# A change to a kernel

A Trainium2 kernel in raw Bass. Each change is traced through the code before it is run; then its result is given, and at the end why.

## The inputs

From the reference program:

~~~python
D_MODEL = 2048
BATCH = 1
SEQ = 256
DEPTH = 1
GRID_W = 64
CTX_LEN = 256
EPS = 1e-6
F32 = jnp.float32
SSD_D_INNER = 2048
SSD_HEADDIM = 64
SSD_HEADS = SSD_D_INNER // SSD_HEADDIM
SSD_GROUPS = 4
SSD_STATE = 128
SSD_CHUNK = 128
SSD_CONV = 5
SSD_GN = SSD_GROUPS * SSD_STATE
SSD_XBC = SSD_D_INNER + 2 * SSD_GN
HY_WIDTH = 2048
HY_ORDER = 2
HY_SHORT = 3
HY_EMB = 33
HY_BANDS = (HY_EMB - 1) // 2
HY_FILTER_HIDDEN = 64
HY_DECAY_TARGET = 1e-2
HY_FAST_DECAY_PCT = 0.3
HY_SLOW_DECAY_PCT = 1.5
N_BRANCH = 2
COL_Z = 0
COL_XBC = COL_Z + SSD_D_INNER
COL_DT = COL_XBC + SSD_XBC
COL_HY = COL_DT + 2 * SSD_HEADS
COL_GATE = COL_HY + (HY_ORDER + 1) * HY_WIDTH
IN_COLS = COL_GATE + N_BRANCH * D_MODEL
MOE_GROUPS = 4
MOE_PER_GROUP = 4
MOE_EXPERTS = MOE_GROUPS * MOE_PER_GROUP
MOE_HIDDEN = 512
MOE_TOPK = 2
kernel_name = 'hybrid_ssd_hyena_hmoe_dit_block'
~~~

The reference program's inputs, by name, type and shape:

~~~text
x: float32 [1, 256, 2048]
c: float32 [1, 2048]
ctx: float32 [1, 256, 2048]
c_ctx: float32 [2048]
ada_w: float32 [1, 2048, 12288]
ada_b: float32 [1, 12288]
norm1_g: float32 [1, 2048]
w_in: float32 [1, 2048, 15424]
ssd_conv_w: float32 [1, 5, 3072]
ssd_conv_b: float32 [1, 3072]
ssd_dt_bias: float32 [1, 2, 32]
ssd_a_log: float32 [1, 2, 32]
ssd_d: float32 [1, 32]
ssd_norm_g: float32 [1, 2048]
w_ssd_out: float32 [1, 2048, 2048]
hy_conv_w: float32 [1, 3, 6144]
hy_conv_b: float32 [1, 6144]
hy_f_w1: float32 [1, 33, 64]
hy_f_b1: float32 [1, 64]
hy_f_freq1: float32 [1, 64]
hy_f_w2: float32 [1, 64, 64]
hy_f_b2: float32 [1, 64]
hy_f_freq2: float32 [1, 64]
hy_f_w3: float32 [1, 64, 8192]
hy_bias: float32 [1, 2, 2048]
w_hy_out: float32 [1, 2048, 2048]
gate_b: float32 [1, 4096]
w_o: float32 [1, 2048, 2048]
norm2_g: float32 [1, 2048]
moe_w_rg: float32 [1, 2048, 4]
moe_b_rg: float32 [1, 4]
moe_w_re: float32 [1, 2048, 16]
moe_b_re: float32 [1, 16]
moe_w_gate: float32 [1, 16, 2048, 512]
moe_w_up: float32 [1, 16, 2048, 512]
moe_w_down: float32 [1, 16, 512, 2048]
final_g: float32 [2048]
~~~

## The kernel

This version passes the check below. Parts that the changes do not touch are left out, as marked.

~~~python
import math
from contextlib import ExitStack
import numpy as np
import concourse.bass as bass
from concourse import mybir
F32 = mybir.dt.float32
F32R = mybir.dt.float32r
ACT = mybir.ActivationFunctionType
ALU = mybir.AluOpType
AX_X = mybir.AxisListType.X
ds = bass.ds
P = 128
D = 2048
L = 256
KT = D // P
TT = L // P
GRID_W = 64
ROWS = L // GRID_W
EPS = 1e-6
HEADS, HDIM, GROUPS, STATE, CONV = 32, 64, 4, 128, 5
GH = HEADS // GROUPS
GC = GH * HDIM
XBC = D + 2 * GROUPS * STATE
# ... lines 24 to 29 left out
FILT, EMB = 64, 33
# ... lines 31 to 33 left out
RAW, HL = 8, 4
# ... lines 35 to 39 left out
VEC_ROWS = [("c", KT), ("c_ctx", KT), ("norm1_g", KT), ("ssd_conv_w", CONV * XBC // P), ("ssd_conv_b", XBC // P),
            ("hy_conv_w", HY_SHORT * 3 * KT), ("hy_conv_b", 3 * KT), ("gate_b", 2 * KT),
            ("ssd_norm_g", KT), ("ada_b", 2 * KT)]
VEC_AT, _n = {}, 0
for _name, _rows in VEC_ROWS:
    VEC_AT[_name] = _n
    _n += _rows
VEC_N = _n
VEC_SLOTS = -(-VEC_N // P)
def shape_constants():
    p, f = np.meshgrid(np.arange(P), np.arange(P), indexing="ij")
    tri = np.stack([p == f, p <= f, p >= f, p > f, p < f, p >= 0]).astype(np.float32)
# ... lines 52 to 54 left out
    feats = np.concatenate([t[:, None], np.cos(bands * w), -np.sin(bands * w)], axis=-1)
# ... lines 56 to 62 left out
    feats = np.concatenate([feats[order[n]] for n in (0, 2, 1, 3)])
# ... lines 64 to 68 left out
    at = L / 2 - 0.5 - n
# ... lines 70 to 81 left out
class Steps:
    def __init__(self, sem):
        self.sem, self.base, self.i, self.per, self.local = sem, 0, None, 0, 0
    def inc(self, ins):
        ins.then_inc(self.sem, 1)
        self.local += 1
        return self.at()
    def at(self, back=0):
        n = self.base + self.local - back
        return n if self.i is None else self.i * self.per + n
    def own(self, eng, ins):
        eng.wait_ge(self.sem, self.inc(ins))
# ... lines 94 to 98 left out
class Box:
    pass
def wview(w):
    return w.rearrange("(kt p) n -> p kt n", p=P)
class Stream:
    def __init__(self, k, sem):
        self.k, self.done = k, 0
        self.full = [sem(f"raw_full{s}") for s in range(RAW)]
        self.w_used, self.hi_ready, self.lo_ready = sem("w_used"), sem("hi_ready"), sem("lo_ready")
        self.base = 0
    def slot(self, j, a):
        return self.k.raw[:, j % RAW, :].rearrange("p (a n) -> p a n", a=a)
    def hi(self, j, a):
        return self.k.w_hi[:, j % HL, :].rearrange("p (a n) -> p a n", a=a)
    def lo(self, j, a):
        return self.k.w_lo[:, j % HL, :].rearrange("p (a n) -> p a n", a=a)
    def load(self, sp, j, src):
        sp.dma_start(self.slot(j, src.shape[1]), src).then_inc(self.full[j % RAW], 16)
    def wait_full(self, eng, i, per, j):
        eng.wait_ge(self.full[j % RAW], i * (16 * per // RAW) + 16 * (self.done // RAW + j // RAW + 1))
    def feed(self, sp, iters, per, src, used, following):
        base = self.base if used is self.lo_ready else 0
        def one(i, last):
            for j in range(per):
                if last and j + RAW >= per and following is None:
                    continue
                sp.wait_ge(used, i * per + (j + 1 + base))
# ... lines 126 to 135 left out
    def split_hi(self, act, i, per, j):
        self.wait_full(act, i, per, j)
        act.wait_ge(self.w_used, i * per + (j + 1 + self.base))
        act.activation(self.k.w_hi[:, j % HL, :], self.k.raw[:, j % RAW, :], ACT.Copy).then_inc(self.hi_ready, 1)
    def split_lo(self, dve, i, per, j):
        dve.wait_ge(self.hi_ready, i * per + (j + 1 + self.base))
        dve.tensor_tensor(self.k.w_lo[:, j % HL, :], self.k.raw[:, j % RAW, :],
                          self.k.w_hi[:, j % HL, :].bitcast(F32), ALU.subtract).then_inc(self.lo_ready, 1)
# ... lines 144 to 147 left out
def build(nc, io, consts):
    ctx = ExitStack()
    with ctx:
# ... lines 151 to 153 left out
        def place(name, shape, dt=F32, at=None):
            size = -(-4 * int(np.prod(shape[1:])) // 32) * 32
            where = addr[0] if at is None else at
            t = nc.alloc_sbuf_tensor_at(name, list(shape), dt, offset=where)
            assert where + size <= end, (name, where + size - end)
            if at is None:
                addr[0] += size
            k.where[name] = (where, where + size)
            return t
        def after(name):
            return k.where[name][1]
        def sem(name):
            return ctx.enter_context(nc.semaphore(name))
        def sems(phase, *names):
            return [sem(f"{phase}_{n}") for n in names]
        k.where = {}
        k.pool_turn = sem("pool_turn")
        k.own = Steps(sem("dve_own"))
        k.psum = [ctx.enter_context(nc.psum_tensor(f"bank{b}", [P, 512], F32)) for b in range(8)]
        k.raw = place("raw", [P, RAW, SUB])
        k.w_hi = place("w_hi", [P, HL, SUB], F32R)
        k.w_lo = place("w_lo", [P, HL, SUB], F32R)
        h_both = place("h", [P, 2, 2, KT, L], F32R)
        k.h_hi, k.h_lo = h_both[:, 0], h_both[:, 1]
# ... lines 178 to 180 left out
        k.tri = place("tri", [P, 6, P])
        k.ident, k.upper, k.lower, k.below, k.above, k.ones = (k.tri[:, n, :] for n in range(6))
        k.vcol = place("vcol", [P, VEC_SLOTS * P])
        k.modc = place("modc", [P, 2, KT, 2])
        k.cpad = place("cpad", [P, KT, 32])
        k.small = place("small", [P, 64])
        k.hmid = place("hmid", [P, L])
        free = addr[0]
        st = Stream(k, sem)
        def vec(name, tile, of=None):
# ... lines 191 to 194 left out
        def ada_src(i, j):
            return ada_w[:, j // 2:j // 2 + 1, ds(i * D + (j % 2) * SUB, SUB)]
        def ada_strips(pe, bank, j, w):
            kt = j // 2
            for n in range(2):
                strip = 2 * (j % 2) + n
                mm = pe.matmul(bank[32 * strip:32 * strip + 32, :], k.cpad[:, kt, :], w[:, 0, n * 512:(n + 1) * 512],
                               start=(kt == 0), stop=(kt == KT - 1))
            return mm
# ... lines 204 to 209 left out
        def xbc_src(i, j):
            return col_src(w_in, COL_XBC, 512, i, j)
        def z_src(i, j):
            return row_src(w_in, 0, GC, i, j)
# ... lines 214 to 414 stand in the diff
        wdt = place("wdt", [P, KT, 2 * HEADS], at=after("xbc_act"))
        pad = place("p2_pad", [P, 2, XPAD + CPAD], at=after("wdt"))
# ... lines 417 to 420 left out
        assert after("p2_acc") <= k.where["p3_dt"][0]
        halves = place("p2_halves", [P, 64], at=after("p3_bc"))
# ... lines 423 to 438 stand in the diff
                sp.dma_start(bc[:, 2:4, :], io["ssd_a_log"].rearrange("a b h -> a (b h)")[0]
                             .partition_broadcast(P).rearrange("p (b h) -> p b h", b=2)).then_inc(s.bc, 16)
                sp.dma_start(bc[:, 4, :], io["ssd_d"][0].partition_broadcast(P)).then_inc(s.bc, 16)
# ... lines 442 to 452 stand in the diff
                    for kt in range(KT):
                        pe.matmul(k.psum[5][:], wdt_s[:, kt, :], k.h_hi[:, :, kt, :], start=(kt == 0), stop=False)
                        mm = pe.matmul(k.psum[5][:], wdt_s[:, kt, :], k.h_lo[:, :, kt, :], start=False,
                                       stop=(kt == KT - 1))
                    mm.then_inc(s.dt_mm, 1)
                def step_tokens():
# ... lines 459 to 464 left out
                def decay_sums():
# ... lines 466 to 483 left out
                    whole = k.psum[7][:, 256:320].rearrange("p (d h) -> p d h", d=2)
                    for d, (first, second) in enumerate(((3, 2), (2, 3))):
# ... lines 486 to 497 stand in the diff
                                w = (st.hi(j, 4)[:, kk, c * P:(c + 1) * P], st.lo(j, 4)[:, kk, c * P:(c + 1) * P])
                                h = ((k.h_hi[:, :, kt, :], k.h_lo[:, :, kt, :]) if both else
# ... lines 500 to 506 stand in the diff
                    pe.wait_ge(s.tok_copied, i * 4 + 2 * p + 2)
                    for c in range(2):
                        for t in range(4):
                            tr = pe.transpose(k.psum[4 + 2 * p + c][:, t * P:(t + 1) * P],
# ... lines 511 to 520 stand in the diff
                pe.wait_ge(s.exps, 1)
                with pe.Fori(1, 5) as i:
                    body(i)
# ... lines 524 to 529 stand in the diff
                def copy_out(i, p, both):
                    act.wait_ge(st.w_used, i * 8 + 4 * p + 4 + HL + st.base)
                    act.wait_ge(s.conved, i * 4 + 2 * p + 2)
                    for c in range(2):
                        x = pad[:, c, 0:XPAD].rearrange("p (r n) -> p r n", r=ROWS)[:, :, 2:2 + GRID_W]
                        ins = act.activation(x, k.psum[2 * p + c][:, 0:L].rearrange("p (r n) -> p r n", r=ROWS),
                                             ACT.Copy)
                        if both:
                            ins = act.activation(pad[:, c, XPAD + 2:XPAD + 2 + L], k.psum[2 * p + c][:, L:2 * L],
                                                 ACT.Copy)
                        ins.then_inc(s.padded, 1)
                def silu(i, p, both):
# ... lines 542 to 551 left out
                def step_highs():
                    act.wait_ge(s.wdt, 16)
                    act.activation(wdt_s[:, :, 0:64], wdt[:], ACT.Copy).then_inc(s.dt_hi, 1)
                def softplus():
                    act.wait_ge(s.bc, 48)
                    act.activation(bc[:, 2:4, :], bc[:, 2:4, :], ACT.Exp).then_inc(s.act, 1)
                    act.wait_ge(s.soft, 1)
                    act.activation(u4[:, 1, :], dtr[:].rearrange("p t n -> p (t n)"), ACT.Abs).then_inc(s.act, 1)
                    act.wait_ge(s.act, 2)
                    act.activation(u4[:, 1, :], u4[:, 1, :], ACT.Exp, scale=-1.0).then_inc(s.act, 1)
                    act.wait_ge(s.soft, 2)
                    act.activation(u4[:, 2, :], u4[:, 3, :], ACT.Ln).then_inc(s.act, 1)
                def decay_exps():
                    act.wait_ge(s.rest, 1)
# ... lines 566 to 594 stand in the diff
                silu(5, 0, False)
                copy_out(5, 1, False)
# ... lines 597 to 602 stand in the diff
                def conv(i, p, both):
                    dve.wait_ge(s.padded, i * 4 + 2 * p + 6)
                    dve.wait_ge(s.silud, i * 4 + 2 * p + 2)
                    n = CH_XC if both else CH_X
                    tile = i * 4 + 2 * p
                    def w(base, c):
                        return k.vcol[:, ds(tile + (base + c), 1)]
                    for c in range(2):
                        own.inc(dve.tensor_scalar(acc[:, c, 0:n], pad[:, c, 0:n], w(VEC_AT["ssd_conv_w"], c),
                                                  w(VEC_AT["ssd_conv_b"], c), ALU.mult, ALU.add))
                    for tap in range(1, CONV):
                        for c in range(2):
                            dve.wait_ge(own.sem, own.at(1))
# ... lines 616 to 620 left out
                    dve.wait_ge(own.sem, own.at())
                    dve.sem_inc(s.conved, 2)
                def tokens(i, p):
                    for c in range(2):
                        dve.wait_ge(s.turned, i * 4 + 2 * p + c + 5)
                        dve.tensor_copy(k.xb[:, :, ds(i * 512 + (2 * p + c) * P, P)],
                                        k.psum[4 + 2 * p + c][:].rearrange("p (t n) -> p t n", t=4)
                                        ).then_inc(s.tok_copied, 1)
                def step_lows():
                    dve.wait_ge(s.dt_hi, 1)
                    dve.tensor_tensor(wdt_s[:, :, 64:P], wdt[:], wdt_s[:, :, 0:64].bitcast(F32),
                                      ALU.subtract).then_inc(s.dt_lo, 1)
                def step_copy():
                    dve.wait_ge(s.dt_mm, 1)
                    dve.tensor_copy(dtx[:], k.psum[5][:]).then_inc(s.dt_sb, 1)
                def softplus():
# ... lines 637 to 639 left out
                    flat = dt3.rearrange("p t n -> p (t n)")
# ... lines 641 to 643 left out
                    dve.sem_inc(s.soft, 1)
                    dve.wait_ge(s.act, 3)
                    own.own(dve, dve.tensor_scalar(u4[:, 3, :], u4[:, 1, :], 1.0, None, ALU.add))
                    dve.sem_inc(s.soft, 1)
# ... lines 648 to 661 left out
                    dve.sem_inc(s.dts, 1)
                def decay_rest():
# ... lines 664 to 667 left out
                        in1=u4[:, 0, 0:64].unsqueeze(1).to_broadcast([P, 2, 64]), op0=ALU.mult, op1=ALU.add))
# ... lines 669 to 700 stand in the diff
        k.y = place("y", [P, TT, D], at=ch)
# ... lines 702 to 706 left out
        hi0, lo0 = k.where["w_hi"][0], k.where["w_lo"][0]
# ... lines 708 to 721 left out
        (s.ada_used, s.ada_row, s.ada_dma, s.ada_sum, s.ada_free, s.staged, s.cb, s.xw, s.states, s.hin, s.yoff, s.spans, s.spans_b,
         s.between, s.dec, s.mix, s.ydiag, s.ydone) = sems(
            "p3", "ada_used", "ada_row", "ada_dma", "ada_sum", "ada_free", "staged", "cb", "xw", "states", "hin", "yoff", "spans",
            "spans_b", "between", "dec", "mix", "ydiag", "ydone")
        ada_b = io["ada_b"][0:1, 2 * D:]
        ada_rows = nc.dram_tensor("ada_rows", (1, 4 * D), F32, kind="Internal").ap()
        k.ada_rows = ada_rows[0]
        with nc.Block() as block:
            @block.sync
            def _(sp):
                st.feed(sp, GROUPS, 32, lambda i, j: ada_src(i + 2, j), s.ada_used, lambda j: z_src(0, j))
            @block.gpsimd
            def _(pool):
                pool.memset(brow[:], 0.0).then_inc(s.ada_sum, 1)
                pool.wait_ge(s.ada_sum, 1)
                pool.sem_inc(s.ada_free, 1)
                with pool.Fori(0, GROUPS) as g:
# ... lines 739 to 744 left out
                    pool.sem_inc(k.pool_turn, 1)
# ... lines 746 to 748 left out
                    pool.sem_inc(s.ada_free, 1)
            @block.tensor
            def _(pe):
                with pe.Fori(0, GROUPS) as g:
                    def ada(part):
                        if part == 0:
                            pe.wait_ge(s.ada_row, g + 1)
                        for j in range(4 * part, 4 * part + 4):
                            st.wait_full(pe, g, 32, j)
                            ada_strips(pe, k.psum[0], j, st.slot(j, 1)).then_inc(s.ada_used, 1)
# ... lines 759 to 779 left out
                    def between(z):
# ... lines 781 to 788 left out
                        mm.then_inc(s.between, 1)
# ... lines 790 to 811 left out
            def _(act):
                act.sem_inc(s.ada_row, 1)
                with act.Fori(0, GROUPS) as g:
                    act.wait_ge(s.ydone, g + 1)
                    act.activation(bgt[:], k.xbc_act[:, ds(g, 1), 0:L].rearrange("p a n -> p (a n)"), ACT.Copy)
                    act.activation(cgt[:], k.ct[:, ds(g, 1), :].rearrange("p a n -> p (a n)"),
                                   ACT.Copy).then_inc(s.staged, 1)
                    def spans_b(z):
                        if z >= 2:
                            act.wait_ge(s.between, g * 4 + z - 1)
                        for h in range(4):
                            col = 4 * (z % 2) + h + HEADS
                            ins = act.activation(spans[z % 2][:, 1, h, :], k.above, ACT.Copy,
                                                 scale=adr[:, z // 2, ds(g * GH + col, 1)])
# ... lines 826 to 844 left out
            def _(dve):
# ... lines 846 to 936 left out
        (z.gate, z.yz, z.sq, z.ms, z.root, z.scaled, z.turned, z.full, z.hi, z.lo, z.sig, z.kept, z.kept0) = sems(
            "p4", "gate", "yz", "sq", "ms", "root", "scaled", "turned", "full", "hi", "lo", "sig", "kept", "kept0")
        def gate_out_src(half, w_out):
            def src(i, j):
# ... lines 941 to 995 left out
            def _(sp):
                st.feed(sp, 1, 192, branch_src, st.lo_ready, lambda j: hyo_src(0, j))
# ... lines 998 to 1509 left out
        LIGHT = MG - 1
# ... lines 1511 to 1518 left out
        pick = place("pick", [P, TT, LIGHT * P], at=gt1_at)
# ... lines 1520 to 1532 left out
        first = nc.alloc_sbuf_tensor_at("first", [P, MG], mybir.dt.int32, offset=after("halves8"))
# ... lines 1534 to 1548 left out
        (s.gated, s.merged, s.in_b, s.in_c, s.in_g, s.hi9, s.lo9, s.read, s.xd) = sems(
            "p7", "gated", "merged", "in_b", "in_c", "in_g", "hi9", "lo9", "read", "xd")
# ... lines 1551 to 1925 left out
                def silu(e):
                    act.wait_ge(st.w_used, gate_slab(e, 7) + 1 + HL + st.base)
                    if e:
                        act.wait_ge(s.hidt, e)
                    for t in range(tiles_of(e)):
                        ins = act.activation(sg[:, t, :], k.psum[t][:], ACT.Copy if little(e) else ACT.Silu)
                    ins.then_inc(s.silud, 1)
# ... lines 1933 to 2347 left out
    arrays, io, consts = {}, {}, {}
# ... lines 2349 to 2353 left out
        io[name] = nc.dram_tensor("in_" + name, a.shape, F32, kind="ExternalInput").ap()
    for name, a in shape_constants().items():
        arrays["table_" + name] = a
        consts[name] = nc.dram_tensor("table_" + name, a.shape, F32, kind="ExternalInput").ap()
# ... lines 2358 to 2361 left out
~~~

## The check

Each version is built for the chip and then run in the instruction-level simulator with its race detector on. The run must end, and the outputs must be finite and agree with the reference within bounds. A version can fail by a data race, a semaphore race, a deadlock, NaN or inf, wrong values, a read of memory that it has not written, or a refusal by the build. The simulator fills memory that was never written with NaN and refuses most reads of bytes that still belong to an earlier tile.

## Change 1, to the kernel above

~~~diff
--- before.py
+++ after.py
@@ -214,201 +214,19 @@
         toks = place("p1_toks", [P, 4, D], at=free)
         mrow = place("p1_mrow", [P, 2, 512], at=after("p1_toks"))
         rows = place("p1_rows", [P, VEC_SLOTS, P], at=after("p1_mrow"))
-        junk = place("p1_junk", [P, D], at=k.where["h_lo"][0])
+        junk = place("p1_junk", [P, D], at=k.where["h_hi"][0])
         feats = place("p1_feats", [EMB, 2 * L], at=after("p1_rows"))
         fw1 = place("p1_fw1", [EMB, FILT], at=after("p1_feats"))
         fw2 = place("p1_fw2", [P, FILT], at=after("p1_fw1"))
         fvec = place("p1_fvec", [P, 4], at=after("p1_fw2"))
         farg = place("p1_farg", [P, 2, L], at=after("p1_fvec"))
         full = place("p1_full", [P, 4, 512], at=k.where["p1_toks"][0])
-        xt = place("p1_xt", [P, KT, 2 * L], at=k.where["w_hi"][0])
-        assert after("p1_xt") <= after("w_lo")
-        s = Box()
-        (s.in_rows, s.in_c, s.in_tok, s.in_small, s.colT, s.cols, s.cact, s.raw_used, s.mrow, s.mT, s.mod, s.act, s.h1mm, s.h1arg, s.hm, s.tokT, s.xt, s.fulls, s.hi, s.lo, s.norm) = sems(
+        xt = place("p1_xt", [P, 2, KT, L], at=k.where["h_lo"][0])
+        f = Box()
+        (f.in_rows, f.in_c, f.in_tok, f.in_small, f.colT, f.cols, f.cact, f.raw_used, f.mrow, f.mT, f.mod, f.act, f.h1mm, f.h1arg, f.hm, f.tokT, f.xt, f.fulls, f.hi, f.lo, f.norm) = sems(
             "p1", "in_rows", "in_c", "in_tok", "in_small", "colT", "cols", "cact", "raw_used", "mrow", "mT", "mod", "act",
             "h1mm", "h1arg", "hm", "tokT", "xt", "fulls", "hi", "lo", "norm")
         ROT = 1.5 * 2.0 ** 23
-        with nc.Block() as block:
-            @block.sync
-            def _(sp):
-                sp.dma_start(k.tri[:], consts["tri"]).then_inc(s.in_c, 16)
-                for name, n in VEC_ROWS:
-                    a = io[name][0] if io[name].ndim > 1 else io[name]
-                    flat = a if a.ndim == 1 else (
-                        a.rearrange("a n -> (a n)"))
-                    src = flat[0:n * P].rearrange("(r m) -> r m", m=P)
-                    r = 0
-                    while r < n:
-                        g = VEC_AT[name] + r
-                        m = min(n - r, P - g % P)
-                        sp.dma_start(rows[g % P:g % P + m, g // P, :], src[r:r + m, :]
-                                     ).then_inc(s.in_c if name in ("c", "c_ctx") else s.in_rows, 16)
-                        r += m
-                    if name == "c_ctx":
-                        for j in range(RAW):
-                            st.load(sp, j, ada_src(0, j))
-                st.feed(sp, 2, 32, ada_src, s.raw_used, lambda j: xbc_src(0, j))
-            n_rows_dma = sum((VEC_AT[n] + m - 1) // P - VEC_AT[n] // P + 1 for n, m in VEC_ROWS[2:])
-            @block.gpsimd
-            def _(pool):
-                pool.dma_start(toks[:, 0:TT, :], io["x"][0].rearrange("(t p) d -> p t d", p=P)).then_inc(s.in_tok, 16)
-                pool.dma_start(toks[:, TT:2 * TT, :],
-                               io["ctx"][0].rearrange("(t p) d -> p t d", p=P)).then_inc(s.in_tok, 16)
-                pool.dma_start(feats[:], consts["feats"]).then_inc(s.in_small, 16)
-                pool.dma_start(fw1[:], io["hy_f_w1"][0]).then_inc(s.in_small, 16)
-                for half in range(2):
-                    rows_ = slice(half * FILT, (half + 1) * FILT)
-                    pool.dma_start(fw2[rows_, :], io["hy_f_w2"][0]).then_inc(s.in_small, 16)
-                    for n, name in enumerate(["hy_f_b1", "hy_f_freq1", "hy_f_b2", "hy_f_freq2"]):
-                        pool.dma_start(fvec[rows_, n:n + 1],
-                                       io[name].rearrange("a m -> m a")).then_inc(s.in_small, 16)
-            @block.tensor
-            def _(pe):
-                pe.wait_ge(s.in_c, 48)
-                pe.transpose(k.psum[4][:, 0:2 * KT], rows[0:2 * KT, 0, :], k.tri[0:2 * KT, 0, 0:2 * KT]).then_inc(s.colT, 1)
-                pe.wait_ge(s.cact, 1)
-                def ada(i, slabs):
-                    for j in slabs:
-                        st.wait_full(pe, i, 32, j)
-                        ada_strips(pe, k.psum[i], j, st.slot(j, 1)).then_inc(s.raw_used, 1)
-                def columns(i):
-                    pe.wait_ge(s.mrow, i + 1)
-                    out = k.psum[7][:, i * 32:(i + 1) * 32].rearrange("p (b v n) -> p b v n", b=4, v=2)
-                    pick = k.ident.rearrange("p (n m) -> p m n", m=32)[:, 0:2, :]
-                    for b in range(4):
-                        mm = pe.matmul(out[:, b, :, :], mrow[:, i, b * P:(b + 1) * P], pick, start=True, stop=True)
-                    mm.then_inc(s.mT, 1)
-                def tokens(kt):
-                    if kt == 0:
-                        pe.wait_ge(s.norm, 4)
-                    if kt >= 2:
-                        pe.wait_ge(s.xt, kt - 1)
-                    for t in range(4):
-                        tr = pe.transpose(k.psum[2 + kt % 2][:, t * P:(t + 1) * P],
-                                          toks[:, t, kt * P:(kt + 1) * P], k.ident)
-                    tr.then_inc(s.tokT, 1)
-                ada(0, range(16))
-                pe.wait_ge(s.in_rows, 16 * n_rows_dma)
-                for g in range(VEC_SLOTS):
-                    m = min(P, VEC_N - g * P)
-                    pe.transpose(k.psum[4][:, g * P:g * P + m], rows[0:m, g, :],
-                                 k.tri[0:m, 0, 0:m]).then_inc(s.colT, 1)
-                pe.wait_ge(s.in_small, 16 * 12)
-                for half in range(2):
-                    mm = pe.matmul(k.psum[5][half * FILT:(half + 1) * FILT, 0:L], fw1[:],
-                                   feats[:, half * L:(half + 1) * L], start=True, stop=True)
-                mm.then_inc(s.h1mm, 1)
-                ada(0, range(16, 32))
-                pe.wait_ge(s.hm, 1)
-                for half in range(2):
-                    rows_ = slice(half * FILT, (half + 1) * FILT)
-                    mm = pe.matmul(k.psum[6][rows_, 0:L], fw2[rows_, :], k.hmid[rows_, :], start=True, stop=True)
-                mm.then_inc(s.h1mm, 1)
-                for kt in range(KT):
-                    ada(1, range(2 * kt, 2 * kt + 2))
-                    tokens(kt)
-                    if kt == 7:
-                        columns(0)
-                columns(1)
-            @block.scalar
-            def _(act):
-                own = Steps(s.act)
-                act.wait_ge(s.cols, 2)
-                act.activation(k.cpad[:, :, 0:2].rearrange("p kt v -> p v kt"),
-                               k.vcol[:, VEC_AT["c"]:VEC_AT["c"] + 2 * KT].rearrange("p (v kt) -> p v kt", v=2),
-                               ACT.Silu).then_inc(s.cact, 1)
-                act.wait_ge(s.in_tok, 32)
-                for t in range(4):
-                    if t:
-                        act.wait_ge(own.sem, own.at())
-                    own.inc(act.activation(junk[:], toks[:, t, :], ACT.Square,
-                                           accum_out=k.small[:, t:t + 1]))
-                act.wait_ge(s.norm, 1)
-                act.activation(k.small[:, 8:12], k.small[:, 4:8], ACT.Sqrt).then_inc(s.norm, 1)
-                act.wait_ge(s.h1arg, 1)
-                act.activation(k.hmid[:], farg[:, 0, :], ACT.Sin).then_inc(s.hm, 1)
-                act.wait_ge(s.h1arg, 2)
-                act.activation(k.hmid[:], farg[:, 0, :], ACT.Sin).then_inc(s.hm, 1)
-                for kt in range(KT):
-                    act.wait_ge(s.tokT, kt + 1)
-                    act.activation(xt[:, kt, :], k.psum[2 + kt % 2][:], ACT.Copy).then_inc(s.xt, 1)
-                act.wait_ge(s.mod, 4)
-                act.wait_ge(s.xt, KT)
-                for kt in range(KT):
-                    for v in range(2):
-                        ins = act.activation(k.h_hi[:, v, kt, :], xt[:, kt, v * L:(v + 1) * L], ACT.Identity,
-                                             bias=k.modc[:, 0, kt, v:v + 1], scale=k.modc[:, 1, kt, v:v + 1])
-                    ins.then_inc(s.hi, 1)
-            @block.vector
-            def _(dve):
-                own = k.own
-                dve.memset(k.cpad[:], 0.0).then_inc(s.cols, 1)
-                dve.wait_ge(s.colT, 1)
-                dve.tensor_copy(k.vcol[:, 0:2 * KT], k.psum[4][:, 0:2 * KT]).then_inc(s.cols, 1)
-                def mod_rows(i):
-                    dve.wait_ge(s.raw_used, i * 32 + 32)
-                    dve.tensor_copy(mrow[:, i, :], k.psum[i][:]).then_inc(s.mrow, 1)
-                def sine_argument(bank, b, freq):
-                    own.own(dve, dve.tensor_scalar(farg[:, 0, :], bank[:, 0:L], fvec[:, b:b + 1],
-                                                   fvec[:, freq:freq + 1], ALU.add, ALU.mult))
-                    own.own(dve, dve.tensor_scalar(farg[:, 1, :], farg[:, 0, :], 1.0 / (2 * math.pi), None, ALU.mult))
-                    own.own(dve, dve.tensor_scalar(farg[:, 1, :], farg[:, 1, :], ROT, None, ALU.add))
-                    own.own(dve, dve.tensor_scalar(farg[:, 1, :], farg[:, 1, :], -ROT, None, ALU.add))
-                    own.own(dve, dve.scalar_tensor_tensor(out=farg[:, 0, :], in0=farg[:, 1, :], scalar=-6.28125,
-                                                          in1=farg[:, 0, :], op0=ALU.mult, op1=ALU.add))
-                    own.own(dve, dve.scalar_tensor_tensor(out=farg[:, 0, :], in0=farg[:, 1, :],
-                                                          scalar=-(2 * math.pi - 6.28125),
-                                                          in1=farg[:, 0, :], op0=ALU.mult, op1=ALU.add))
-                    own.own(dve, dve.tensor_scalar(farg[:, 0, :], farg[:, 0, :], math.pi, -math.pi, ALU.min, ALU.max))
-                    dve.sem_inc(s.h1arg, 1)
-                dve.wait_ge(s.act, 4)
-                dve.tensor_scalar(k.small[:, 4:8], k.small[:, 0:4], 1.0 / D, EPS, ALU.mult,
-                                  ALU.add).then_inc(s.norm, 1)
-                dve.wait_ge(s.norm, 2)
-                own.own(dve, dve.reciprocal(k.small[:, 12:16], k.small[:, 8:12]))
-                for t in range(4):
-                    ins = dve.tensor_scalar(toks[:, t, :], toks[:, t, :], k.small[:, 12 + t:13 + t], None, ALU.mult)
-                    own.own(dve, ins)
-                dve.sem_inc(s.norm, 2)
-                dve.wait_ge(s.colT, 1 + VEC_SLOTS)
-                dve.wait_ge(s.cact, 1)
-                dve.tensor_copy(k.vcol[:, 0:VEC_N], k.psum[4][:, 0:VEC_N]).then_inc(s.cols, 1)
-                dve.wait_ge(s.h1mm, 1)
-                sine_argument(k.psum[5], 0, 1)
-                dve.wait_ge(s.h1mm, 2)
-                sine_argument(k.psum[6], 2, 3)
-                mod_rows(0)
-                mod_rows(1)
-                dve.wait_ge(s.mT, 2)
-                m = k.psum[7][:, 0:4 * KT].rearrange("p (h b v n) -> p h v n b", h=2, b=4, v=2)
-                bias = k.vcol[:, VEC_AT["ada_b"]:VEC_AT["ada_b"] + 2 * KT].rearrange("p (h n b) -> p h n b", h=2, b=4)
-                for v in range(2):
-                    dve.tensor_tensor(k.modc[:, :, :, v].rearrange("p h (n b) -> p h n b", b=4), m[:, :, v, :, :], bias,
-                                      ALU.add).then_inc(s.mod, 1)
-                dve.wait_ge(s.mod, 2)
-                gain = k.vcol[:, VEC_AT["norm1_g"]:VEC_AT["norm1_g"] + KT]
-                for v in range(2):
-                    dve.scalar_tensor_tensor(out=k.modc[:, 1, :, v], in0=k.modc[:, 1, :, v], scalar=1.0,
-                                             in1=gain, op0=ALU.add, op1=ALU.mult).then_inc(s.mod, 1)
-                dve.wait_ge(s.mod, 4)
-                dve.wait_ge(s.cols, 3)
-                dve.wait_ge(s.xt, KT)
-                def modulated(kt):
-                    if kt >= 4:
-                        dve.wait_ge(s.lo, kt - 3)
-                    for v in range(2):
-                        dve.tensor_scalar(full[:, kt % 4, v * L:(v + 1) * L], xt[:, kt, v * L:(v + 1) * L],
-                                          k.modc[:, 1, kt, v:v + 1], k.modc[:, 0, kt, v:v + 1],
-                                          ALU.mult, ALU.add).then_inc(s.fulls, 1)
-                modulated(0)
-                for kt in range(KT):
-                    if kt + 1 < KT:
-                        modulated(kt + 1)
-                    dve.wait_ge(s.fulls, 2 * kt + 2)
-                    dve.wait_ge(s.hi, kt + 1)
-                    dve.tensor_tensor(k.h_lo[:, :, kt, :], full[:, kt % 4, :].rearrange("p (v n) -> p v n", v=2),
-                                      k.h_hi[:, :, kt, :].bitcast(F32), ALU.subtract).then_inc(s.lo, 1)
-        st.done += 64
         k.xb = place("xb", [P, 4, XB], at=free)
         k.ct = place("ct", [P, GROUPS, L], at=after("xb"))
         k.xbc_act = place("xbc_act", [P, 4, 512], at=after("ct"))
@@ -423,16 +241,36 @@
         dtx = place("p2_dtx", [P, 512], at=k.where["wdt"][0])
         ex = place("p3_ex", [P, 8, 64], at=after("p2_dtx"))
         u4 = place("p2_u", [P, 4, 256], at=k.where["ct"][0])
-        wdt_s = place("p2_wdt_s", [P, KT, P], F32R, at=free + 4 * 512)
+        wdt_s = place("p2_wdt_s", [P, KT, P], F32R, at=free + 8192)
         s = Box()
         (s.padded, s.conved, s.silud, s.turned, s.tok_copied, s.zeroed,
          s.wdt, s.bc, s.dt_hi, s.dt_lo, s.dt_mm, s.dt_sb, s.dt_tok, s.soft, s.act, s.dts, s.sums, s.rest,
          s.exps) = sems(
             "p2", "padded", "conved", "silud", "turned", "tok_copied", "zeroed", "wdt", "bc", "dt_hi", "dt_lo", "dt_mm",
             "dt_sb", "dt_tok", "soft", "act", "dts", "sums", "rest", "exps")
+        n_rows_dma = sum((VEC_AT[n] + m - 1) // P - VEC_AT[n] // P + 1 for n, m in VEC_ROWS[2:])
         with nc.Block() as block:
             @block.sync
             def _(sp):
+                st.done = 0
+                sp.dma_start(k.tri[:], consts["tri"]).then_inc(f.in_c, 16)
+                for name, n in VEC_ROWS:
+                    a = io[name][0] if io[name].ndim > 1 else io[name]
+                    flat = a if a.ndim == 1 else (
+                        a.rearrange("a n -> (a n)"))
+                    src = flat[0:n * P].rearrange("(r m) -> r m", m=P)
+                    r = 0
+                    while r < n:
+                        g = VEC_AT[name] + r
+                        m = min(n - r, P - g % P)
+                        sp.dma_start(rows[g % P:g % P + m, g // P, :], src[r:r + m, :]
+                                     ).then_inc(f.in_c if name in ("c", "c_ctx") else f.in_rows, 16)
+                        r += m
+                    if name == "c_ctx":
+                        for j in range(RAW):
+                            st.load(sp, j, ada_src(0, j))
+                st.feed(sp, 2, 32, ada_src, f.raw_used, lambda j: xbc_src(0, j))
+                st.done = 64
                 sp.dma_start(wdt[:], w_in[:, :, COL_DT:COL_HY]).then_inc(s.wdt, 16)
                 sp.dma_start(bc[:, 0:2, :], io["ssd_dt_bias"].rearrange("a b h -> a (b h)")[0]
                              .partition_broadcast(P).rearrange("p (b h) -> p b h", b=2)).then_inc(s.bc, 16)
@@ -442,11 +280,73 @@
                 st.feed(sp, 6, 8, xbc_src, st.lo_ready, lambda j: ada_src(2, j))
             @block.gpsimd
             def _(pool):
+                st.done = 0
+                pool.dma_start(toks[:, 0:TT, :], io["x"][0].rearrange("(t p) d -> p t d", p=P)).then_inc(f.in_tok, 16)
+                pool.dma_start(toks[:, TT:2 * TT, :],
+                               io["ctx"][0].rearrange("(t p) d -> p t d", p=P)).then_inc(f.in_tok, 16)
+                pool.dma_start(feats[:], consts["feats"]).then_inc(f.in_small, 16)
+                pool.dma_start(fw1[:], io["hy_f_w1"][0]).then_inc(f.in_small, 16)
+                for half in range(2):
+                    rows_ = slice(half * FILT, (half + 1) * FILT)
+                    pool.dma_start(fw2[rows_, :], io["hy_f_w2"][0]).then_inc(f.in_small, 16)
+                    for n, name in enumerate(["hy_f_b1", "hy_f_freq1", "hy_f_b2", "hy_f_freq2"]):
+                        pool.dma_start(fvec[rows_, n:n + 1],
+                                       io[name].rearrange("a m -> m a")).then_inc(f.in_small, 16)
+                st.done = 64
                 pool.memset(pad[:], 0.0).then_inc(s.zeroed, 1)
+                pool.wait_ge(f.in_c, 48)
                 pool.tensor_tensor(halves[:], k.ident[:, 0:64], k.ident[:, 64:P], ALU.add).then_inc(s.zeroed, 1)
             @block.tensor
             def _(pe):
+                st.done = 0
                 pe.sem_inc(st.w_used, HL)
+                pe.wait_ge(f.in_c, 48)
+                pe.transpose(k.psum[4][:, 0:2 * KT], rows[0:2 * KT, 0, :], k.tri[0:2 * KT, 0, 0:2 * KT]).then_inc(f.colT, 1)
+                pe.wait_ge(f.cact, 1)
+                def ada(i, slabs):
+                    for j in slabs:
+                        st.wait_full(pe, i, 32, j)
+                        ada_strips(pe, k.psum[i], j, st.slot(j, 1)).then_inc(f.raw_used, 1)
+                def columns(i):
+                    pe.wait_ge(f.mrow, i + 1)
+                    out = k.psum[7][:, i * 32:(i + 1) * 32].rearrange("p (b v n) -> p b v n", b=4, v=2)
+                    pick = k.ident.rearrange("p (n m) -> p m n", m=32)[:, 0:2, :]
+                    for b in range(4):
+                        mm = pe.matmul(out[:, b, :, :], mrow[:, i, b * P:(b + 1) * P], pick, start=True, stop=True)
+                    mm.then_inc(f.mT, 1)
+                def tokens(kt):
+                    if kt == 0:
+                        pe.wait_ge(f.norm, 4)
+                    if kt >= 2:
+                        pe.wait_ge(f.xt, kt - 1)
+                    for t in range(4):
+                        tr = pe.transpose(k.psum[2 + kt % 2][:, t * P:(t + 1) * P],
+                                          toks[:, t, kt * P:(kt + 1) * P], k.ident)
+                    tr.then_inc(f.tokT, 1)
+                ada(0, range(16))
+                pe.wait_ge(f.in_rows, 16 * n_rows_dma)
+                for g in range(VEC_SLOTS):
+                    m = min(P, VEC_N - g * P)
+                    pe.transpose(k.psum[4][:, g * P:g * P + m], rows[0:m, g, :],
+                                 k.tri[0:m, 0, 0:m]).then_inc(f.colT, 1)
+                pe.wait_ge(f.in_small, 16 * 12)
+                for half in range(2):
+                    mm = pe.matmul(k.psum[5][half * FILT:(half + 1) * FILT, 0:L], fw1[:],
+                                   feats[:, half * L:(half + 1) * L], start=True, stop=True)
+                mm.then_inc(f.h1mm, 1)
+                ada(0, range(16, 32))
+                pe.wait_ge(f.hm, 1)
+                for half in range(2):
+                    rows_ = slice(half * FILT, (half + 1) * FILT)
+                    mm = pe.matmul(k.psum[6][rows_, 0:L], fw2[rows_, :], k.hmid[rows_, :], start=True, stop=True)
+                mm.then_inc(f.h1mm, 1)
+                for kt in range(KT):
+                    ada(1, range(2 * kt, 2 * kt + 2))
+                    tokens(kt)
+                    if kt == 7:
+                        columns(0)
+                columns(1)
+                st.done = 64
                 pe.sem_inc(s.turned, 4)
                 def steps():
                     pe.wait_ge(s.dt_lo, 1)
@@ -486,12 +386,14 @@
                         pe.matmul(whole[:, d, :], k.ones, a[:, first, d, :], start=True, stop=False)
                         mm = pe.matmul(whole[:, d, :], k.ones, a[:, second, d, :], start=False, stop=True)
                     mm.then_inc(s.sums, 1)
-                def project(i, p, both, between=()):
+                def project(i, p, both, between, first):
                     pe.wait_ge(s.padded, i * 4 + 2 * p + 2)
                     n = 512 if both else L
                     for q in range(4):
                         j = 4 * p + q
                         pe.wait_ge(st.lo_ready, i * 8 + j + 1 + st.base)
+                        if first and p == 0:
+                            pe.wait_ge(f.lo, 4 * q + 4)
                         for c in range(2):
                             for kk in range(4):
                                 kt = 4 * q + kk
@@ -500,7 +402,7 @@
                                      (k.h_hi[:, 0, kt, :], k.h_lo[:, 0, kt, :]))
                                 mm = mm3(pe, k.psum[2 * p + c][:, 0:n], w, h, kt == 0, kt == KT - 1)
                         mm.then_inc(st.w_used, 1)
-                        if q < len(between):
+                        if q in between:
                             between[q]()
                 def turn(i, p):
                     pe.wait_ge(s.silud, i * 4 + 2 * p + 4)
@@ -511,10 +413,10 @@
                                               k.xbc_act[:, 2 * p + c, t * P:(t + 1) * P], k.ident)
                         tr.then_inc(s.turned, 1)
                 def body(i, first=False, last=False):
-                    project(i, 0, not last, (steps, step_tokens) if first else ())
+                    project(i, 0, not last, {3: steps} if first else {}, first)
                     if not first:
                         turn(i - 1, 1)
-                    project(i, 1, not last, (decay_sums,) if first else ())
+                    project(i, 1, not last, {0: step_tokens, 2: decay_sums} if first else {}, first)
                     if not last:
                         turn(i, 0)
                 body(0, first=True)
@@ -524,6 +426,39 @@
                 body(5, last=True)
             @block.scalar
             def _(act):
+                st.done = 0
+                own = Steps(f.act)
+                act.wait_ge(f.cols, 2)
+                act.activation(k.cpad[:, :, 0:2].rearrange("p kt v -> p v kt"),
+                               k.vcol[:, VEC_AT["c"]:VEC_AT["c"] + 2 * KT].rearrange("p (v kt) -> p v kt", v=2),
+                               ACT.Silu).then_inc(f.cact, 1)
+                act.wait_ge(f.in_tok, 32)
+                for t in range(4):
+                    if t:
+                        act.wait_ge(own.sem, own.at())
+                    own.inc(act.activation(junk[:], toks[:, t, :], ACT.Square,
+                                           accum_out=k.small[:, t:t + 1]))
+                act.wait_ge(f.norm, 1)
+                act.activation(k.small[:, 8:12], k.small[:, 4:8], ACT.Sqrt).then_inc(f.norm, 1)
+                act.wait_ge(f.h1arg, 1)
+                act.activation(k.hmid[:], farg[:, 0, :], ACT.Sin).then_inc(f.hm, 1)
+                act.wait_ge(f.h1arg, 2)
+                act.activation(k.hmid[:], farg[:, 0, :], ACT.Sin).then_inc(f.hm, 1)
+                for kt in range(KT):
+                    act.wait_ge(f.tokT, kt + 1)
+                    act.activation(xt[:, :, kt, :], k.psum[2 + kt % 2][:].rearrange("p (v n) -> p v n", v=2),
+                                   ACT.Copy).then_inc(f.xt, 1)
+                act.wait_ge(f.mod, 4)
+                act.wait_ge(f.xt, KT)
+                for kt in range(KT):
+                    for v in range(2):
+                        ins = act.activation(k.h_hi[:, v, kt, :], xt[:, v, kt, :], ACT.Identity,
+                                             bias=k.modc[:, 0, kt, v:v + 1], scale=k.modc[:, 1, kt, v:v + 1])
+                    ins.then_inc(f.hi, 1)
+                    if kt % 4 == 0:
+                        st.done = 64
+                        st.split_hi(act, 0, 8, kt // 4)
+                st.done = 64
                 act.sem_inc(s.padded, 4)
                 act.sem_inc(s.silud, 2)
                 act.wait_ge(s.zeroed, 1)
@@ -566,29 +501,28 @@
                     for a, b in ((0, 4), (6, 8)):
                         act.activation(ex[:, a:b, :].rearrange("p n h -> p (n h)"), k.psum[6][:, a * 64:b * 64], ACT.Exp)
                     act.activation(ex[:, 4:6, :], ex[:, 4:6, :], ACT.Exp).then_inc(s.exps, 1)
-                def body(i, first=False, last=False):
+                def first_body():
+                    step_highs()
+                    for j in (4, 5, 6):
+                        st.split_hi(act, 0, 8, j)
+                    copy_out(0, 0, True)
+                    softplus()
+                    st.split_hi(act, 0, 8, 7)
+                    decay_exps()
+                def body(i, last=False):
                     st.split_hi(act, i, 8, 0)
-                    if not first:
-                        silu(i - 1, 0, True)
+                    silu(i - 1, 0, True)
                     for j in (1, 2):
                         st.split_hi(act, i, 8, j)
-                        if first and j == 1:
-                            step_highs()
-                    if not first:
-                        copy_out(i - 1, 1, True)
+                    copy_out(i - 1, 1, True)
                     for j in (3, 4):
                         st.split_hi(act, i, 8, j)
-                    if not first:
-                        silu(i - 1, 1, True)
-                    st.split_hi(act, i, 8, 5)
-                    if first:
-                        softplus()
-                    st.split_hi(act, i, 8, 6)
+                    silu(i - 1, 1, True)
+                    for j in (5, 6):
+                        st.split_hi(act, i, 8, j)
                     copy_out(i, 0, not last)
                     st.split_hi(act, i, 8, 7)
-                    if first:
-                        decay_exps()
-                body(0, first=True)
+                first_body()
                 with act.Fori(1, 5) as i:
                     body(i)
                 body(5, last=True)
@@ -597,6 +531,78 @@
                 silu(5, 1, False)
             @block.vector
             def _(dve):
+                st.done = 0
+                own = k.own
+                dve.memset(k.cpad[:], 0.0).then_inc(f.cols, 1)
+                dve.wait_ge(f.colT, 1)
+                dve.tensor_copy(k.vcol[:, 0:2 * KT], k.psum[4][:, 0:2 * KT]).then_inc(f.cols, 1)
+                def mod_rows(i):
+                    dve.wait_ge(f.raw_used, i * 32 + 32)
+                    dve.tensor_copy(mrow[:, i, :], k.psum[i][:]).then_inc(f.mrow, 1)
+                def sine_argument(bank, b, freq):
+                    own.own(dve, dve.tensor_scalar(farg[:, 0, :], bank[:, 0:L], fvec[:, b:b + 1],
+                                                   fvec[:, freq:freq + 1], ALU.add, ALU.mult))
+                    own.own(dve, dve.tensor_scalar(farg[:, 1, :], farg[:, 0, :], 1.0 / (2 * math.pi), None, ALU.mult))
+                    own.own(dve, dve.tensor_scalar(farg[:, 1, :], farg[:, 1, :], ROT, None, ALU.add))
+                    own.own(dve, dve.tensor_scalar(farg[:, 1, :], farg[:, 1, :], -ROT, None, ALU.add))
+                    own.own(dve, dve.scalar_tensor_tensor(out=farg[:, 0, :], in0=farg[:, 1, :], scalar=-6.28125,
+                                                          in1=farg[:, 0, :], op0=ALU.mult, op1=ALU.add))
+                    own.own(dve, dve.scalar_tensor_tensor(out=farg[:, 0, :], in0=farg[:, 1, :],
+                                                          scalar=-(2 * math.pi - 6.28125),
+                                                          in1=farg[:, 0, :], op0=ALU.mult, op1=ALU.add))
+                    own.own(dve, dve.tensor_scalar(farg[:, 0, :], farg[:, 0, :], math.pi, -math.pi, ALU.min, ALU.max))
+                    dve.sem_inc(f.h1arg, 1)
+                dve.wait_ge(f.act, 4)
+                dve.tensor_scalar(k.small[:, 4:8], k.small[:, 0:4], 1.0 / D, EPS, ALU.mult,
+                                  ALU.add).then_inc(f.norm, 1)
+                dve.wait_ge(f.norm, 2)
+                own.own(dve, dve.reciprocal(k.small[:, 12:16], k.small[:, 8:12]))
+                for t in range(4):
+                    ins = dve.tensor_scalar(toks[:, t, :], toks[:, t, :], k.small[:, 12 + t:13 + t], None, ALU.mult)
+                    own.own(dve, ins)
+                dve.sem_inc(f.norm, 2)
+                dve.wait_ge(f.colT, 1 + VEC_SLOTS)
+                dve.wait_ge(f.cact, 1)
+                dve.tensor_copy(k.vcol[:, 0:VEC_N], k.psum[4][:, 0:VEC_N]).then_inc(f.cols, 1)
+                dve.wait_ge(f.h1mm, 1)
+                sine_argument(k.psum[5], 0, 1)
+                dve.wait_ge(f.h1mm, 2)
+                sine_argument(k.psum[6], 2, 3)
+                mod_rows(0)
+                mod_rows(1)
+                dve.wait_ge(f.mT, 2)
+                m = k.psum[7][:, 0:4 * KT].rearrange("p (h b v n) -> p h v n b", h=2, b=4, v=2)
+                bias = k.vcol[:, VEC_AT["ada_b"]:VEC_AT["ada_b"] + 2 * KT].rearrange("p (h n b) -> p h n b", h=2, b=4)
+                for v in range(2):
+                    dve.tensor_tensor(k.modc[:, :, :, v].rearrange("p h (n b) -> p h n b", b=4), m[:, :, v, :, :], bias,
+                                      ALU.add).then_inc(f.mod, 1)
+                dve.wait_ge(f.mod, 2)
+                gain = k.vcol[:, VEC_AT["norm1_g"]:VEC_AT["norm1_g"] + KT]
+                for v in range(2):
+                    dve.scalar_tensor_tensor(out=k.modc[:, 1, :, v], in0=k.modc[:, 1, :, v], scalar=1.0,
+                                             in1=gain, op0=ALU.add, op1=ALU.mult).then_inc(f.mod, 1)
+                dve.wait_ge(f.mod, 4)
+                dve.wait_ge(f.cols, 3)
+                dve.wait_ge(f.xt, KT)
+                def modulated(kt):
+                    if kt >= 4:
+                        dve.wait_ge(f.lo, kt - 3)
+                    for v in range(2):
+                        dve.tensor_scalar(full[:, kt % 4, v * L:(v + 1) * L], xt[:, v, kt, :],
+                                          k.modc[:, 1, kt, v:v + 1], k.modc[:, 0, kt, v:v + 1],
+                                          ALU.mult, ALU.add).then_inc(f.fulls, 1)
+                modulated(0)
+                for kt in range(KT):
+                    if kt + 1 < KT:
+                        modulated(kt + 1)
+                    dve.wait_ge(f.fulls, 2 * kt + 2)
+                    dve.wait_ge(f.hi, kt + 1)
+                    dve.tensor_tensor(k.h_lo[:, :, kt, :], full[:, kt % 4, :].rearrange("p (v n) -> p v n", v=2),
+                                      k.h_hi[:, :, kt, :].bitcast(F32), ALU.subtract).then_inc(f.lo, 1)
+                    if kt % 4 == 3:
+                        st.done = 64
+                        st.split_lo(dve, 0, 8, kt // 4)
+                st.done = 64
                 own = k.own
                 dve.sem_inc(s.conved, 2)
                 dve.sem_inc(s.tok_copied, 4)
@@ -669,32 +675,33 @@
                     dve.tensor_scalar(ex[:, 4:6, :], ex[:, 4:6, :], 0.0, None, ALU.min).then_inc(s.rest, 1)
                     dve.wait_ge(s.exps, 1)
                     own.own(dve, dve.tensor_tensor(ex[:, 2:6, :], ex[:, 2:6, :], dtr[:], ALU.mult))
-                def body(i, first=False, last=False):
+                def first_body():
+                    step_lows()
+                    st.split_lo(dve, 0, 8, 4)
+                    step_copy()
+                    for j in (5, 6):
+                        st.split_lo(dve, 0, 8, j)
+                    softplus()
+                    st.split_lo(dve, 0, 8, 7)
+                    conv(0, 0, True)
+                    decay_rest()
+                def body(i, last=False):
                     for j in range(4):
                         st.split_lo(dve, i, 8, j)
-                        if first and j == 1:
-                            step_lows()
-                    if not first:
-                        tokens(i - 1, 0)
-                        conv(i - 1, 1, True)
-                    else:
-                        step_copy()
+                    tokens(i - 1, 0)
+                    conv(i - 1, 1, True)
                     for j in range(4, 8):
                         st.split_lo(dve, i, 8, j)
-                        if first and j == 5:
-                            softplus()
-                    if not first:
-                        tokens(i - 1, 1)
+                    tokens(i - 1, 1)
                     conv(i, 0, not last)
-                    if first:
-                        decay_rest()
-                body(0, first=True)
+                first_body()
                 with dve.Fori(1, 5) as i:
                     own.enter(i, 20, 1)
                     body(i)
                     own.leave(5)
                 body(5, last=True)
                 conv(5, 1, False)
+        st.done = 64
         st.done += 48
         st.base += 48
         ch, cl = k.where["h_hi"][0] + 4 * KT * L, k.where["h_lo"][0] + 4 * KT * L
~~~

### Trace

1. Hunks in order.
 - Placement: `junk` moves from `h_lo` to `h_hi`. `xt` moves from `w_hi` to `h_lo` with shape [P,2,KT,L]. The phase 1 semaphores are renamed from `s` to `f`, and the phase 1 Block is deleted.
 - `wdt_s` moves from `free + 2048` to `free + 8192`.
 - Sync, Pool, PE, ACT and DVE: the phase 1 code goes to the front of each phase 2 queue, with `st.done` set to 0 and then 64. Pool gains a wait on `f.in_c`.
 - `project` gains waits on `f.lo`, and `between` becomes a dict: `steps` after q=3 of p=0, `step_tokens` after q=0 of p=1, `decay_sums` after q=2 of p=1.
 - ACT and DVE: splits 0 to 3 of group 0 move into the modulation loops, and `first_body` handles the rest.
 - After the block, `st.done = 64` precedes `+= 48`.

2. Byte ranges relative to `free`.
 - Phase 1: `toks` 0–32768, `mrow` to 36864. VEC_N is 16+16+16+120+24+144+48+32+16+32 = 464, so there are 4 slots. `rows` ends at 38912, `feats` at 40960, `fw1` at 41216, `fw2` at 41472, `fvec` at 41504 and `farg` at 43552.
 - Phase 2: `tokens` runs for i up to 4, so XB is at least 2560 and `xb` takes at least 40960 bytes. `ct` then ends at 45056, `xbc_act` at 53248 and `wdt` at 57344, with `pad` after it.
 - Does the early `pool.memset(pad[:], 0.0)` or the `wdt` DMA hit live phase 1 bytes? Both start above 43552, so neither does. The placement of `p3_bc` is left out, but the assert puts `p3_dt` at or above the end of `p2_acc`.

3. `u4` lies on `ct`, 40960–45056, over `fw1`, `fw2`, `fvec` and `farg`. The PE reads of the weights precede `f.h1mm` 2, which DVE waits for. ACT's second Sin reads `farg`. DVE later passes `dve.wait_ge(f.xt, KT)`, whose increments sit on later ACT instructions, and the Trainium skill calls the ScalarE queue strict FIFO. DVE first writes `u4` in `softplus`, after that wait.

4. `full` covers 0–8192 and `wdt_s` 8192–16384, so they are disjoint. The old offset 2048 would have met `full` while DVE still reads it. `wdt_s` does cover `toks[:,1,:]`. ACT writes it in `step_highs` after `f.xt` reached 16. Each `xt` copy waited for `f.tokT` kt+1, so every transpose has read `toks`.
 Does `tokens(0,0)` hit `wdt_s`? With XB 2560, t=1 starts at byte 10240, inside it. That write is in DVE's `body(1)`, after `step_copy` waited for `s.dt_mm`, which is on the last matmul reading `wdt_s`. Closed.

5. `junk` in `h_hi`: its four writes raise `f.act` to 4, DVE waits for that before `f.norm` 1, and ACT waits for `f.norm` 1 before any `h_hi` write.

6. `xt` shares bytes exactly with `h_lo`, both [2,16,256] in 4-byte elements, 32768 bytes. The write of `h_lo[:, :, kt, :]` destroys `xt[:, :, kt, :]`. For kt=0, DVE waits `f.fulls` 2 (its own two reads) and `f.hi` 1 (both ACT reads). For kt=7 it waits 16 and 8, and for kt=15 it waits 32 and 16. `modulated(kt + 1)` reads another kt row, not yet overwritten. Each row is read fully before its overwrite.

7. Splits during modulation. ACT at kt=0,4,8,12 runs j=0..3. `split_hi` waits `w_used` ≥ 1..4, met by `pe.sem_inc(st.w_used, HL)`. `wait_full` gives 16*(8+0+1) = 144 per slot: eight ada loads and then the xbc load. The ada total is 64 loads over 8 slots, 8 each, so 144 is right. Sync issues the xbc loads from `f.raw_used`, which PE finishes in `ada(1, ...)` before the last transpose. `w_hi` no longer holds `xt`, so the write is clear. DVE at kt=3,7,11,15 waits `hi_ready` 1..4. ACT waits for nothing from DVE inside that loop beyond `f.mod` 4, so there is no cycle.

8. PE reads of h. At q=0 of p=0 it waits `f.lo` 4 and reads kt 0..3; at q=3 it waits 16. `f.lo` follows `f.hi` through DVE, so `h_hi` is covered too. p=1 follows on the same engine with all 16 ready. `steps` reads all kt after q=3. PE's first wait, `s.padded` ≥ 2, is met by ACT's `sem_inc(s.padded, 4)` after its loop. That costs overlap but does not block anything.

9. PSUM without the barrier.
 - Banks 0 and 1 are rewritten by project(0,0). DVE's `mod_rows` reads precede `f.mrow` 2, on which `columns(1)` waited.
 - Banks 2 and 3: ACT's `xt` copies completed before `f.xt` 16, and `f.lo` follows.
 - Bank 4 was read before `f.cols` 3, bank 5 by an `own.own` instruction before the modulation, and bank 7 before `f.mod` 2. All precede `f.lo`.
 - Bank 5 is written by `steps`, read by `step_copy`, and rewritten by `turn(0, 0)`. `step_tokens` consumes `dtx` and runs before that turn, but its wait and its target bank are in omitted lines. Nothing printed puts it in bank 2 or 3, now being accumulated at that point.

10. Deadlock walk of group 0. `w_used` starts at 4, and q=0..3 make it 5..8. ACT does `step_highs`, then splits 4, 5 and 6 needing 5, 6 and 7, then `copy_out` needing 0+4+HL = 8 and `conved` 2 (pre-incremented). DVE does `step_lows`, split 4, then `step_copy` on `dt_mm`. PE's `steps` needs `dt_lo`, which is earlier on DVE, so that is met.
 DVE then runs splits 5 and 6 and enters `softplus`. PE at p=1 q=0 needs `lo_ready` 5 and runs `step_tokens`. ACT's `softplus` comes after `copy_out`, and both sides alternate on `s.soft` and `s.act`. PE q=1 and q=2 need 6 and 7, both given before DVE's `softplus`. `decay_sums` follows `dts`, then q=3 needs 8. ACT split 7 needs `w_used` 8 and DVE split 7 needs `hi_ready` 8: met. `conv(0,0)` needs `padded` 6 (4+2) and `silud` 2. `decay_rest` and `decay_exps` then exchange `rest` and `exps`. PE's `turn(0,0)` needs `silud` 4 from ACT's `body(1)`, whose first split needs `w_used` 9, given at p=1 q=0. No cycle.

11. Remaining.
 - Pool's `f.in_c` 48 is tri + c + c_ctx, one DMA each, so `ident` has landed before `halves` is built.
 - `conv` reads `vcol` after `f.cols` 3.
 - `wdt` is overwritten by `dtx` only after `dt_mm`, behind both split reads.
 - `xt[:, :, kt, :]` and the rearranged bank are both [P,2,256], legal for ACT.
 - 64+48 = 112 restores the old `st.done`, and each queue sets its own value before its splits.
 - The number of `own` increments is unchanged.

12. No fault was found. The riskiest new access is the `h_lo` write over live `xt`, closed by `dve.wait_ge(f.hi, kt + 1)` with `f.fulls`. The residual doubt is the bank used by the omitted `step_tokens`. A pass is expected.

Verdict before the run: it passes the check (chance of passing: 84 in 100).

### Result

The version passed the check.

## Why change 1 passed

A near version failed with a data race:

~~~text
RaceCondition: Single-core race (core 0)
READ(raw_49) without proper synchronization with prior op WRITE(raw_49) that updates raw_full0 to 144, but this READ only waited on raw_full0 >= 128. The prior op is SDMA packets on HWDGE queue of SP (qSPDynamicHW) engines 0,1,2,3,4,5,6,7,8,9,10,11,12,13,14,15 (#77 on engine 0).
Prior Instruction I-228 :  SP DMACopy wait:S[p1_raw_used]>=57 out=[dt.float32@raw_49_set:[[8192, 128], [256, 4], [1, 256]]] in=[dt.float32@in_w_in_set+2048:[[15424, 128], [1974272, 4], [1, 256]]] queue=qSPDynamicHW mode=Copy oob_is_err=True cce_op=AluOpType.bypass single_packet=False ant_dge_precooked=True  update:S[raw_full0]+=16
[cut]
~~~

From that version to this one:

~~~diff
--- before.py
+++ after.py
@@ -457,4 +457,5 @@
                     ins.then_inc(f.hi, 1)
                     if kt % 4 == 0:
+                        st.done = 64
                         st.split_hi(act, 0, 8, kt // 4)
                 st.done = 64
@@ -600,4 +601,5 @@
                                       k.h_hi[:, :, kt, :].bitcast(F32), ALU.subtract).then_inc(f.lo, 1)
                     if kt % 4 == 3:
+                        st.done = 64
                         st.split_lo(dve, 0, 8, kt // 4)
                 st.done = 64
~~~

The new overlap could break most easily at ACT's early read of `raw`. Group 0's `split_hi` now runs in the queue that began with `st.done = 0`, with no Block boundary to carry the new count. `wait_full` takes its threshold from `self.done` while the program is written.

For j=0, `st.done = 64` gives 16*(8+0+1) = 144, the value that the first xbc load brings to `raw_full0`. The near version lacked the assignment inside the loop, so its wait was 16*(0+0+1) = 16, long satisfied by the first ada load.

Its message agrees: the write I-228 brings `raw_full0` to 144, while the read is covered only up to 128. The 128 is likely inherited from PE, whose slab 24 of i=1 waits 64+16*4 = 128 and reaches ACT through `f.mrow`, `f.mT` and `f.mod`. The wait on `p1_raw_used` >= 57 is that slab's release, 32+25.

The rule comes from the message and code: a read must be ordered after the load that fills it, here by a wait for that load's count, its own or, as in `split_lo`, one passed on through `hi_ready`. The DVE assignment changes no printed wait, because `split_lo` uses `hi_ready` and `st.base`.

`xt` over `h_lo` holds because `dve.wait_ge(f.hi, kt + 1)` and the `f.fulls` wait order both readers before each overwrite.

The trace in hindsight. The forecast was right. Step 7 decided it: it computed 144 per slot from eight ada loads plus one xbc load, and step 11 noted that each queue sets its value before its splits. Neither quoted the in-loop `st.done = 64`, and step 12 ranked the `h_lo` overlay as riskiest rather than this wait.

Step 9's doubt about the bank of `step_tokens`, and step 2's about the left-out placement of `p3_bc`, rested on unprinted lines. The pass settles both for the simulator only; a chip was not run.

To carry over. When blocks are merged and a wait threshold comes from a build-time counter, recompute it at each moved wait in each queue, and compare it with the semaphore value of the load that fills that slot.
